# A change to a kernel

A Trainium2 kernel in Tile. Each change is traced through the code before it is run; then its result is given, and at the end why.

## The inputs

From the reference program:

~~~python
D_MODEL = 1024
BATCH = 1
SEQ = 512
DEPTH = 1
HEAD_DIM = 64
N_Q_HEADS = 8
N_KV_HEADS = 2
Q_GROUP = N_Q_HEADS // N_KV_HEADS
ATTN_WIDTH = N_Q_HEADS * HEAD_DIM
KV_WIDTH = N_KV_HEADS * HEAD_DIM
WINDOW = 128
ATTN_BLOCK = 128
ROPE_DIM = HEAD_DIM // 4
ROPE_THETA = 500000.0
N_G_HEADS = 8
G_HEAD_DIM = 64
GMLP_WIDTH = N_G_HEADS * G_HEAD_DIM
CHUNK = 128
MIX_WIDTH = ATTN_WIDTH + GMLP_WIDTH
IN_WIDTH = ATTN_WIDTH + 2 * KV_WIDTH + 2 * GMLP_WIDTH
SPLITS = (ATTN_WIDTH, ATTN_WIDTH + KV_WIDTH, ATTN_WIDTH + 2 * KV_WIDTH,
          ATTN_WIDTH + 2 * KV_WIDTH + GMLP_WIDTH)
N_EXPERTS = 32
TOP_K = 4
D_EXPERT = D_MODEL
SWIGLU_LIMIT = 7.0
SWIGLU_ALPHA = 1.702
EXPERT_BLOCK = 256
LN_EPS = 1e-5
DEEPNORM_ALPHA = (2.0 * DEPTH) ** 0.25
DEEPNORM_BETA = (8.0 * DEPTH) ** -0.25
kernel_name = "hybrid_swa_sink_gmlp_moe_deepnorm"
_first_inputs = setup_inputs
_narrow_inputs = setup_inputs
~~~

The reference program's inputs, by name, type and shape:

~~~text
x: float32 [1, 512, 1024]
positions: int32 [1, 512]
ln_in_g: float32 [1024]
ln_in_b: float32 [1024]
w_in: float32 [1, 1024, 1792]
b_in: float32 [1, 1792]
sinks: float32 [1, 8]
gn_g: float32 [1, 64]
gn_b: float32 [1, 64]
w_s: float32 [1, 8, 128, 128]
b_s: float32 [1, 8, 128]
w_out: float32 [1, 1024, 1024]
b_out: float32 [1, 1024]
ln1_g: float32 [1, 1024]
ln1_b: float32 [1, 1024]
w_router: float32 [1, 1024, 32]
b_router: float32 [1, 32]
w_gate_up: float32 [1, 32, 1024, 2048]
b_gate_up: float32 [1, 32, 2048]
w_down: float32 [1, 32, 1024, 1024]
b_down: float32 [1, 32, 1024]
ln2_g: float32 [1, 1024]
ln2_b: float32 [1, 1024]
~~~

## The kernel

This version passes the check below. Parts that the changes do not touch are left out, as marked.

~~~python
import math
from contextlib import ExitStack, contextmanager
import numpy as np
import concourse.bass as bass
import concourse.tile as tile
from concourse import mybir
from concourse._compat import with_exitstack
from concourse.masks import make_identity
F32 = mybir.dt.float32
F32R = mybir.dt.float32r
BF = mybir.dt.bfloat16
I32 = mybir.dt.int32
# ... lines 13 to 15 left out
OP = mybir.AluOpType
AX = mybir.AxisListType
PSUM = bass.MemoryType.PSUM
P = 128
D = 1024
S = 512
T = S // P
KT = D // P
HD = 64
NQ = 8
NKV = 2
E = 32
# ... lines 28 to 42 left out
INV_FREQ = [float(v) for v in np.float32(500000.0) ** (-np.arange(0, 16, 2, dtype=np.float32) / np.float32(16))]
# ... lines 44 to 57 left out
PLAN = "L SS SS X SS SS X SS SS " + "L " * 13 + "SS SS"
@with_exitstack
def kernel_body(ctx: ExitStack, tc: tile.TileContext, x, pos, gb_in, w_in, b_in, sinks,
# ... lines 61 to 63 left out
    def rows(ap, n):
        return bass.AP(tensor=ap.tensor, offset=ap.offset, ap=[[0, P], [1, n]])
    const = ctx.enter_context(tc.tile_pool(name="const", bufs=1))
    ring = ctx.enter_context(tc.tile_pool(name="ring", bufs=NRING_A, reuse_waits="tile"))
    split = ctx.enter_context(tc.tile_pool(name="split", bufs=NSPLIT))
    dram = ctx.enter_context(tc.tile_pool(name="dram", bufs=1, space=bass.MemoryType.DRAM))
    h1d = dram.tile([S, D], F32, name="h1d")
    keep = ctx.enter_context(tc.tile_pool(name="keep", bufs=1))
    late = ExitStack()
    psp = ExitStack()
    ps = [psp.enter_context(tc.tile_pool(name="psp", bufs=1, space=PSUM))]
    def ps_pair(tag):
        return ps[0].tile([P, 2, 512], F32, name=tag)
    def ps_one():
        return ps[0].tile([P, 512], F32, name="accA", bufs=T)
    def ps_acc():
        return ps[0].tile([P, 2, 512], F32, name="acc", bufs=3)
    def ps_m():
        return ps[0].tile([P, 512], F32, name="misc", bufs=2)
# ... lines 83 to 96 left out
    def in_order():
        traced = nc.cur_bb.bb.instructions
        n = len(traced)
        yield
        for i in traced[n:]:
            if i.engine in last:
                tc.add_manual_dep(i, last[i.engine].name, mybir.DependencyInfo(
                    mybir.DependencyClass.NoSync, mybir.DependencyReason.DATA), reason="in_order")
            last[i.engine] = i
# ... lines 106 to 115 left out
    class Stream:
        def __init__(self):
            self.raw, self.parts, self.taken, self.done = [], {}, 0, 0
        def add(self, raw):
            self.raw.append(raw)
# ... lines 121 to 131 left out
    def neg_rsqrt(pool, dst, src, shape, scale, tag, vec=None):
# ... lines 133 to 135 left out
        vec.tensor_scalar(a, src, scale / 2, EPS / 2, op0=OP.mult, op1=OP.add)
        vec.tensor_scalar(y.bitcast(I32), a.bitcast(I32), -0.5, SEED, op0=OP.mult, op1=OP.add)
# ... lines 138 to 155 left out
    hn = keep.tile([P, T, D], F32, name="hn")
    with ExitStack() as pc:
        def rpool(stack, name, bufs):
            return stack.enter_context(tc.tile_pool(name=name, bufs=bufs, side="right", reuse_waits="tile"))
        pw = rpool(pc, "pw", 1)
        wk = rpool(pc, "wk", 2)
        pi = pc.enter_context(ExitStack())
        pin = rpool(pi, "pin", 1)
        p0 = pi.enter_context(ExitStack())
# ... lines 165 to 168 left out
        post = pst.tile([P, T], I32, name="post")
# ... lines 170 to 174 left out
        raws.append(load_w(win[:, 4:8, 0:512]))
# ... lines 176 to 183 left out
        nc.gpsimd.affine_select(out=mup, in_=ones, pattern=[[-1, P]], compare_op=OP.is_gt, fill=0.0,
# ... lines 185 to 196 left out
        raws.append(raw_kv)
        bin_t = pin.tile([P, 768], F32, name="bin")
        nc.sync.dma_start(out=bin_t, in_=rows(b_in, 768))
        bg_raw = pst.tile([33, D], F32, name="bgr")
        nc.gpsimd.memset(bg_raw, 0.0)
        for p in (0, 32):
            nc.sync.dma_start(out=bg_raw[p:p + 1], in_=bass.AP(tensor=b_in.tensor, offset=b_in.offset + 768,
                                                              ap=[[0, 1], [1, D]]))
# ... lines 205 to 213 left out
        bo = pin.tile([P, D], F32, name="bo")
        nc.sync.dma_start(out=bo, in_=rows(b_out, D))
        wov = w_out.rearrange("o (k p) e -> p (o k) e", p=P)
        gbb = ring_tile([P, 4, 512]).rearrange("p a b -> p (a b)").rearrange("p (a d) -> p a d", d=D)
        for j in range(2):
            nc.sync.dma_start(out=gbb[:, j], in_=bass.AP(tensor=gb_in.tensor, offset=gb_in.offset + j * D,
                                                         ap=[[0, P], [1, D]]))
        for c in (0, 512):
            raws += [load_w(wov[:, 0:4, c:c + 512]), load_w(wov[:, 4:8, c:c + 512])]
        for raw in raws:
            stream.add(raw)
        gbp = ps_m()
# ... lines 226 to 232 left out
        def three(o, t, k, hi, lo, first, last):
            a = tT[:, 0, k, t * P:(t + 1) * P]
            b = tT[:, 1, k, t * P:(t + 1) * P]
            nc.tensor.matmul(o, lhsT=a, rhs=hi, start=first, stop=False)
# ... lines 237 to 239 left out
        def bn(t, j):
            if t not in st:
                st[t] = wk.tile([P, 2, 6], F32, name="st%d" % t, bufs=1)
            nc.vector.bn_stats(st[t][:, j], hn[:, t, j * 512:(j + 1) * 512])
        def norm_in(ts):
            mv = wk.tile([P, len(ts), 2], F32, name="mv%d" % len(ts))
            for j, t in enumerate(ts):
                nc.vector.bn_aggr(mv[:, j], st[t])
            r, b = finish(wk, mv, len(ts))
            for j, t in enumerate(ts):
                nc.vector.tensor_scalar(hn[:, t], hn[:, t], r[:, j:j + 1], b[:, j:j + 1], op0=OP.mult, op1=OP.add)
        def turn_in(ts, q, eng):
# ... lines 252 to 254 left out
            pt = ps_m()
# ... lines 256 to 260 left out
            for i in range(kn):
                k = q * kn + i
                o = pt[:, i * n * P:(i + 1) * n * P]
                if eng == "v":
                    nc.vector.tensor_scalar(hf[:, i], o, gb[:, 0, k:k + 1], gb[:, 1, k:k + 1], op0=OP.mult, op1=OP.add)
# ... lines 266 to 271 left out
        akv = ps_pair("accD").rearrange("p a (b c) -> p (a b) c", c=256)
# ... lines 273 to 285 left out
        def rotary():
# ... lines 287 to 289 left out
            nc.gpsimd.tensor_tensor(ang, posf[:, :, None].to_broadcast([P, T, 8]),
                                    inv[:, None, :].to_broadcast([P, T, 8]), op=OP.mult)
# ... lines 292 to 299 left out
            def rnd(dst, src, scale):
                v.tensor_scalar(dst, src, scale, MAGIC, op0=OP.mult, op1=OP.add)
                v.tensor_scalar(dst, dst, -MAGIC, None, op0=OP.add)
# ... lines 303 to 323 left out
            v.tensor_scalar(trm[:, 1], trm[:, 0], math.pi / 2, None, op0=OP.add)
            v.tensor_scalar(nred[:, 0], trm[:, 1], PIF, None, op0=OP.is_gt)
# ... lines 326 to 328 left out
        with in_order():
            rot = rotary()
            next(rot)
# ... lines 332 to 334 left out
            wq.append(stream.take(0, nc.vector))
            wq.append(stream.take(0, nc.gpsimd))
# ... lines 337 to 340 left out
            next(rot)
# ... lines 342 to 344 left out
            wq.append(stream.take(0, nc.gpsimd))
            wq.append(stream.take(0, nc.gpsimd))
# ... lines 347 to 356 left out
            wkv.append(stream.take(0, nc.gpsimd))
            wkv.append(stream.take(0, nc.gpsimd))
# ... lines 359 to 375 left out
            bg = pin.tile([33, D], F32R, name="bg")
# ... lines 377 to 380 left out
        p0.close()
        pa = pi.enter_context(ExitStack())
# ... lines 383 to 389 left out
        def rope(t0, c0, nh):
            ap = qk[:, t0:t0 + 2, c0:c0 + nh * HD].rearrange("p t (h d) -> p t h d", d=HD)
            sh = [P, 2, nh, 8]
            sb, cb = (sc[:, j, t0:t0 + 2, None, :].to_broadcast(sh) for j in range(2))
            r = pin.tile([P, 4] + sh[1:], F32, name="rp%d" % nh)
# ... lines 395 to 406 left out
        def gating():
# ... lines 408 to 422 left out
            first.extend((acc, parts))
# ... lines 424 to 430 left out
        first = []
        def spatial(g):
            pm = ps_pair("accD").rearrange("p a b -> p (a b)")
# ... lines 434 to 436 left out
            for j in range(4):
                h = 4 * g + j
                gs = gu[:, :, h * HD:(h + 1) * HD]
                nc.vector.scalar_tensor_tensor(gs, pmv[j], bst[:, h:h + 1], gs, op0=OP.add, op1=OP.mult)
        def turn_out(t, k0):
            src = gu if k0 else qk
            pt = ps_m()
            for k in range(4):
                nc.tensor.transpose(pt[:, k * P:(k + 1) * P], src[:, t, k * P:(k + 1) * P], ident)
            pv = pt.rearrange("p (k q) -> p k q", k=4)
            ks, ts = slice(k0, k0 + 4), slice(t * P, (t + 1) * P)
            nc.scalar.copy(out=tT[:, 0, ks, ts], in_=pv)
            nc.vector.tensor_sub(tT[:, 1, ks, ts], pv, tT[:, 0, ks, ts])
        def out_half(t, k, parts=None):
            hi, lo = (parts or first[1])[k % 4 // 2]
            three(first[0][t], t, k, hi[:, k % 2], lo[:, k % 2], k == 0, k == KT - 1)
        fill = gating()
        def run(n):
            for _ in range(n):
                next(fill, None)
# ... lines 457 to 468 left out
        def turn_k(n):
            khf = H[n][0].bitcast(F32)
            pt = ps_m()
# ... lines 472 to 476 left out
        def turn_q(n, g):
            qhf = H[n][1].bitcast(F32)
            pt = ps_m()
# ... lines 480 to 488 left out
        def scores(n, g):
            sp = ps_pair("accD").rearrange("p a b -> p (a b)").rearrange("p (h j) -> p h j", j=256)
# ... lines 491 to 501 left out
        def largest(n, g):
            sp, sb = A[n, g]
            nc.vector.copy_predicated(sb, msel[:, None, :].to_broadcast([P, 4, P]), sp[:, :, P:256])
            sm = att.tile([P, 5, 4], F32, name="sm", bufs=2)
            sk = sink_t[:, g * 4:g * 4 + 4]
            nc.vector.reduce_max(sm[:, 0], sb, axis=AX.X)
# ... lines 508 to 517 left out
        def turn_p(n, g):
            sb, sm = A[n, g]
            pt = ps_m()
# ... lines 521 to 524 left out
            nc.vector.tensor_mul(pcur, ptv, mlow[:, None, :].to_broadcast([P, 4, P]))
            pprv = None
            if n:
                pprv = att.tile([P, 4, P], F32, name="pprv", bufs=2)
                nc.vector.tensor_mul(pprv, ptv, mup[:, None, :].to_broadcast([P, 4, P]))
# ... lines 530 to 532 left out
        def values(n, g):
            pcur, pprv, sm = A[n, g]
            po = ps_m()
# ... lines 536 to 542 left out
        def weighted(n, g):
            po, sm = A.pop((n, g))
            nc.vector.tensor_tensor(qk[:, n, g * 256:(g + 1) * 256].rearrange("p (h d) -> p h d", d=HD),
                                    po[:, 0:256].rearrange("p (h d) -> p h d", d=HD),
                                    sm[:, 4, :, None].to_broadcast([P, 4, HD]), op=OP.mult)
        def gate_norm():
            gm = pin.tile([P, 2, T, NQ], F32, name="gm")
            sq = [gu[:, t:t + 2].rearrange("p t (h d) -> p t h d", d=HD) for t in (0, 2)]
            sh = [P, 2, NQ, HD]
            for t in (0, 2):
                nc.vector.reduce_sum(gm[:, 0, t:t + 2], gvh[:, t:t + 2], axis=AX.X)
                nc.vector.tensor_scalar(gm[:, 0, t:t + 2], gm[:, 0, t:t + 2], 1.0 / HD, None, op0=OP.mult)
                nc.gpsimd.tensor_tensor(gvh[:, t:t + 2], gvh[:, t:t + 2],
                                        gm[:, 0, t:t + 2, :, None].to_broadcast(sh), op=OP.subtract)
# ... lines 557 to 560 left out
            for t in (0, 2):
                nc.vector.reduce_sum(gm[:, 1, t:t + 2], sq[t // 2], axis=AX.X)
            yield
            neg_rsqrt(pin, gm[:, 0], gm[:, 1], [T, NQ], 1.0 / HD, "nr8")
            for t in (0, 2):
                gt = gvh[:, t:t + 2]
                eng = nc.gpsimd if t == 0 else nc.vector
                eng.tensor_tensor(gt, gt, gm[:, 0, t:t + 2, :, None].to_broadcast(sh), op=OP.mult)
                nc.gpsimd.tensor_mul(gt, gt, gng[:, None, None, :].to_broadcast(sh))
                nc.gpsimd.tensor_add(gt, gt, gnb[:, None, None, :].to_broadcast(sh))
# ... lines 571 to 581 left out
        def slot(i):
# ... lines 583 to 600 left out
            if i in (4, 5):
                next(gn)
# ... lines 603 to 607 left out
        with in_order():
# ... lines 609 to 637 left out
            for i in range(2 * T + 1):
                slot(i)
                if i < 3:
                    next(res, None)
                elif i in (3, 5):
                    next(gn)
                elif i > 5:
                    next(res, None)
# ... lines 646 to 657 left out
        pa.close()
        pi.close()
        rt = ctx.enter_context(tc.tile_pool(name="rt", bufs=1, reuse_waits="tile"))
        ring_b = late.enter_context(tc.tile_pool(name="ringb", bufs=NRING_B, reuse_waits="tile"))
        rings.append((ring_b, NRING_B))
        wk2 = rpool(pc, "wk2", 2)
        l1 = [wk2.tile([P, D], F32, name="bc") for _ in range(2)]
        nc.sync.dma_start(out=l1[0], in_=rows(ln1_g, D))
        nc.sync.dma_start(out=l1[1], in_=rows(ln1_b, D))
# ... lines 667 to 679 left out
                           allow_small_or_imprecise_dtypes=True)
        prow = rt.tile([P, 1], F32, name="prow")
        iota(prow, 1, cm=1)
        ie = rt.tile([P, E], F32, name="ie")
        iota(ie, E)
        slot1 = rt.tile([P, 2 * P], F32, name="slot1")
        nc.gpsimd.memset(slot1[:, 192:256], -1.0)
        iota(slot1[:, 0:192], 192, base=1)
        itok = rt.tile([P, S], F32, name="itok")
        iota(itok, S)
        oneb = rt.tile([P, P], BF, name="oneb")
        nc.gpsimd.memset(oneb, 1.0)
        before = rt.tile([P, P], BF, name="before")
        nc.gpsimd.affine_select(out=before, in_=oneb, pattern=[[1, P]], compare_op=OP.is_gt, fill=0.0,
                                base=0, channel_multiplier=-1)
        mhalf = rt.tile([P, 2, P], F32, name="mhalf")
        nc.gpsimd.memset(mhalf, 1.0)
        nc.gpsimd.memset(mhalf[:, 1, 64:P], 0.0)
        base = rt.tile([P, E], F32, name="base")
        nc.vector.tensor_scalar(base, ie, -1.0, float(E - 1), op0=OP.mult, op1=OP.add)
        nc.vector.memset(base[:, 0:1], 1.0e6)
        tmpc = rt.tile([P, 4], F32, name="tmpc")
        nc.vector.tensor_copy(tmpc[:, 0:1], prow)
        for j in range(1, 4):
            nc.vector.tensor_scalar(tmpc[:, 3:4], prow, float(j * E), float(-E), op0=OP.is_ge, op1=OP.mult)
            nc.vector.tensor_add(tmpc[:, 0:1], tmpc[:, 0:1], tmpc[:, 3:4])
        nc.vector.tensor_scalar(tmpc[:, 1:2], tmpc[:, 0:1], 0.0, 1.0e6 - (E - 1), op0=OP.is_equal, op1=OP.mult)
        nc.vector.tensor_scalar(tmpc[:, 2:3], tmpc[:, 0:1], -1.0, float(E - 1), op0=OP.mult, op1=OP.add)
        nc.vector.tensor_add(tmpc[:, 2:3], tmpc[:, 2:3], tmpc[:, 1:2])
        zro = rt.tile([P, E], F32, name="zro")
# ... lines 710 to 719 stand in the diff
            nc.gpsimd.tensor_copy(two[j * E:(j + 1) * E], ident[j * E:(j + 1) * E, j * E:(j + 1) * E])
        bt = rt.tile([P, D], F32R, name="bt")
        braw = wk2.tile([P, D], F32, name="braw", bufs=1)
        for j in range(4):
            nc.sync.dma_start(out=braw[j * E:(j + 1) * E], in_=b_gu[0, :, j // 2 * D:j // 2 * D + D])
# ... lines 725 to 730 stand in the diff
            pt = ps_m()
            nc.tensor.transpose(pt[:, 0:KT], lb, ident[0:KT, 0:KT])
            lbT = wk2.tile([P, KT], F32, name="lbT", bufs=1)
            nc.vector.tensor_copy(lbT, pt[:, 0:KT])
            yield
            pt = ps_m()
            for k in range(KT):
                nc.tensor.matmul(pt[0:1, 0:E], lhsT=lbT[:, k:k + 1], rhs=wr[:, k], start=k == 0, stop=k == KT - 1)
            row = wk2.tile([1, E], F32, name="row", bufs=1)
            nc.vector.tensor_copy(row, pt[0:1, 0:E])
            yield
            pt = ps_m()
            nc.tensor.matmul(pt[:, 0:E], lhsT=mhalf[0:1, 0], rhs=row, start=True, stop=True)
            nc.vector.tensor_add(brt, brt, pt[:, 0:E])
            yield
        Q, L = {}, {}
        def second(t, ks):
            if t not in L:
                L[t] = ps_one() if t else ps_pair("accD")[:, 0]
            for k in ks:
                hi, lo = sp2[2 + k // 2]
                three(L[t], t, k, hi[:, k % 2], lo[:, k % 2], k == 0, k == KT - 1)
        def add(t, c):
            if t not in Q:
                Q[t] = wk2.tile([P, 4], F32, name="q1")
            h = hn[:, t, c * 512:(c + 1) * 512]
            a = L[t] if c else first[0][t]
            nc.vector.scalar_tensor_tensor(h, a, 1.0, h, op0=OP.mult, op1=OP.add, accum_out=Q[t][:, c:c + 1])
        def center(t):
            q = Q[t]
            nc.vector.tensor_scalar(q[:, 2:3], q[:, 0:1], q[:, 1:2], -1.0 / D, op0=OP.add, op1=OP.mult)
            junk = wk2.tile([P, D], BF, name="junk", bufs=1)
            nc.scalar.activation(junk, hn[:, t], AF.Square, bias=q[:, 2:3], scale=1.0, accum_out=q[:, 3:4])
            gm = L[t, "g"] = wk2.tile([P, D], F32, name="gm", bufs=1)
            for c in range(2):
                cs = slice(c * 512, c * 512 + 512)
                nc.vector.scalar_tensor_tensor(gm[:, cs], hn[:, t, cs], q[:, 2:3], l1[0][:, cs], op0=OP.add, op1=OP.mult)
            neg_rsqrt(wk, q[:, 3:4], q[:, 3:4], [1], 1.0 / D, "nr1", nc.gpsimd if t < T - 1 else nc.vector)
        def turn_h(t):
            hT = L[t, "h"] = hidden()
            for c in range(2):
                pt = ps_m()
                for j in range(4):
                    k = c * 4 + j
                    nc.tensor.transpose(pt[:, j * P:(j + 1) * P], L[t, "g"][:, k * P:(k + 1) * P], ident)
                pv = pt.rearrange("p (k q) -> p k q", k=4)
                ks = slice(c * 4, c * 4 + 4)
                nc.scalar.copy(out=hT[:, ks, 0], in_=pv)
                nc.vector.tensor_sub(hT[:, ks, 1], pv, hT[:, ks, 0])
        def logits(t):
            hT, pl = L[t, "h"], L[t]
            for k in range(KT):
                nc.tensor.matmul(pl[0:2 * E, 0:2 * P], lhsT=wrh[:, k].rearrange("p a e -> p (a e)"), rhs=hT[:, k],
                                 start=k == 0, stop=k == KT - 1)
            lt = wk.tile([2 * E, 2 * P], F32, name="lt")
            nc.scalar.copy(out=lt, in_=pl[0:2 * E, 0:2 * P])
            L[t, "t"] = lt
        def gather_logits(t):
            lt = L[t, "t"]
            pl = L[t, "l"] = ps_m()
            for j in range(2):
                nc.tensor.matmul(pl[:, 0:E], lhsT=lt[:, j * P:(j + 1) * P], rhs=two, start=j == 0, stop=j == 1)
        def scaled(t):
            r, g = Q[t][:, 3:4], L[t, "g"]
            if t < T - 1:
                nc.scalar.activation(hn[:, t], g, AF.Copy, scale=r)
                nc.gpsimd.tensor_add(hn[:, t], hn[:, t], l1[1])
            else:
                for c in range(2):
                    cs = slice(c * 512, (c + 1) * 512)
                    nc.vector.scalar_tensor_tensor(hn[:, t, cs], g[:, cs], r, l1[1][:, cs], op0=OP.mult, op1=OP.add)
            (nc.gpsimd if t < T - 1 else nc.scalar).dma_start(out=h1d[t * P:(t + 1) * P, :], in_=hn[:, t])
        def route(t):
            lg = wk.tile([P, E], F32, name="lg")
# ... lines 805 to 825 stand in the diff
                if t < T:
# ... lines 827 to 840 stand in the diff
                    second(t, range(3, 5))
                if t == 0:
                    next(rb)
# ... lines 844 to 851 stand in the diff
                    next(rb)
                if t < T:
# ... lines 854 to 865 stand in the diff
    nx, nl, ns = words.count("X"), words.count("L"), 2 * words.count("SS")
    assert words[0] == "L" and nx + nl + ns == E
    nxt = {"X": 1, "L": 1 + nx, "SS": nx + nl}
    steps = []
    for i, w in enumerate(words):
        if i == 0:
            steps.append((0, "L", 0))
        elif w == "SS":
            steps += [(nxt[w], "S", 0), (nxt[w] + 1, "S", 1)]
            nxt[w] += 2
        else:
            steps.append((nxt[w], w, 0))
            nxt[w] += 1
# ... lines 879 to 897 stand in the diff
    order = keep.tile([1, E], I32, name="order")
    over = keep.tile([1, E + 1], I32, name="over")
    god = dram.tile([P, T, E], F32, name="god")
    def routing():
        nc.vector.tensor_copy(M2[:, :, 1:4], M2[:, :, 0:1].to_broadcast([P, T, 3, E]))
        pc_ = ps_m()
        for t in range(T):
            nc.tensor.matmul(pc_[:, 0:1], lhsT=M2[:, t].rearrange("p a e -> p (a e)"), rhs=oneb[:, 0:1],
                             start=t == 0, stop=t == T - 1)
        pr_ = ps_m()
        for t in range(T):
            nc.tensor.matmul(pr_[:, 0:E], lhsT=oneb, rhs=M2[:, t, 0], start=t == 0, stop=t == T - 1)
        cc = moe.tile([P, 2], F32, name="cc")
        nc.vector.tensor_copy(cc[:, 0:1], pc_[:, 0:1])
        nc.vector.scalar_tensor_tensor(cc[:, 1:2], cc[:, 0:1], float(E), tmpc[:, 2:3], op0=OP.mult, op1=OP.add)
        rowk = moe.tile([P, E], F32, name="rowk")
        nc.vector.scalar_tensor_tensor(rowk, pr_[:, 0:E], float(E), base, op0=OP.mult, op1=OP.add)
        nc.vector.tensor_scalar(rowk, rowk, cc[:, 1:2], None, op0=OP.is_gt)
        nc.vector.reduce_sum(cc[:, 0:1], rowk, axis=AX.X)
        nc.vector.tensor_scalar(perm, ie, cc[:, 0:1], None, op0=OP.is_equal)
        nc.vector.tensor_copy(permr, perm[0:E])
        po_ = ps_m()
        nc.tensor.matmul(po_[0:1, 0:E], lhsT=prow[0:E], rhs=perm[0:E], start=True, stop=True)
        nc.vector.tensor_copy(order, po_[0:1, 0:E])
    def tables():
        trt = mw.tile([E, 3, S], F32R, name="y")
        for j in range(3):
            pg = ps_m()
            for t in range(T):
                nc.tensor.transpose(pg[0:E, t * P:(t + 1) * P], tabf[:, j, t], ident)
            nc.vector.tensor_copy(trt[:, j], pg[0:E])
            yield
        pg = ps_m()
# ... lines 931 to 934 left out
        pv = pg[:, 0:3 * T * E].rearrange("p (j t e) -> p j t e", j=3, t=T)
        nc.vector.tensor_copy(vpos, pv[:, 0])
        for j in range(2):
            nc.vector.tensor_copy(aux[:, :, :, 1 + j], pv[:, 1 + j])
        yield
        capr = mw.tile([P, E], F32, name="capr", bufs=1)
# ... lines 941 to 944 left out
        gover = mw.tile([P, T, E], F32, name="sh", bufs=1)
        nc.vector.tensor_tensor(gover, vpos, capr[:, None, :].to_broadcast([P, T, E]), op=OP.is_gt)
        ovs = mw.tile([P, E], F32, name="capr2", bufs=1)
        nc.vector.reduce_sum(ovs, gover.rearrange("p t e -> p e t"), axis=AX.X)
        pg = ps_m()
        nc.tensor.matmul(pg[0:1, 0:E], lhsT=slot1[:, 0:1], rhs=ovs, start=True, stop=True)
        nc.vector.tensor_copy(over[:, 0:E], pg[0:1, 0:E])
        ovt = mw.tile([1, 1], F32, name="ovt", bufs=1)
        nc.vector.reduce_sum(ovt, pg[0:1, 0:E], axis=AX.X)
        nc.vector.tensor_copy(over[:, E:E + 1], ovt)
        gsum = mw.tile([P, T, E], F32, name="oh", bufs=1)
        nc.gpsimd.tensor_add(gsum, aux.bitcast(F32)[:, :, :, 1], aux.bitcast(F32)[:, :, :, 2])
# ... lines 957 to 959 left out
    def residual():
        wdn = mw.tile([3 * E, S], F32R, name="sh", bufs=1)
        braw = mw.tile([3 * E, D], F32, name="sg")
        for j in range(3):
            nc.gpsimd.dma_start(out=braw[j * E:(j + 1) * E], in_=b_dn[0])
        bdn = mw.tile([3 * E, D], F32R, name="y")
        nc.scalar.copy(out=bdn, in_=braw)
        nc.vector.tensor_sub(bdn[E:E2], braw[E:E2], bdn[E:E2])
        gl = mw.tile([P, T, 3, E], F32, name="oh", bufs=1)
        for j, a in enumerate((1, 1, 2)):
            nc.gpsimd.tensor_copy(gl[:, :, j], tabf[:, a])
        pg = ps_m()
# ... lines 972 to 974 left out
        for t in range(T):
            for c in range(2):
                pg = ps_m()
                nc.tensor.matmul(pg, lhsT=wdn[:, t * P:(t + 1) * P], rhs=bdn[:, c * 512:(c + 1) * 512],
                                 start=True, stop=True)
                h = hn[:, t, c * 512:(c + 1) * 512]
                nc.vector.scalar_tensor_tensor(h, h, ALPHA, pg, op0=OP.mult, op1=OP.add)
                yield
    guv = w_gu.rearrange("o e (k p q) (g c j) -> o e k p q c g j", p=P, q=2, g=2, c=2)
    dnv = w_dn.rearrange("o e (k p q) d -> o e k p (q d)", p=P, q=2)
    regs = {}
    def expert(i):
        r = steps[i][0]
        if i == 0:
            return 0
        if r not in regs:
            regs[r] = nc.sync.value_load(order[0:1, r:r + 1], min_val=0, max_val=E - 1)
        return regs[r]
    def fetch(i, j):
        e = expert(i)
        raw = ring_tile([P, 4, 512])
        sel = e if i == 0 else bass.ds(e, 1)
        if j < 8:
            c, k = divmod(j, 4)
            src = guv[0, e, k, :, :, c] if i == 0 else guv[0, sel, k, :, :, c].rearrange("o p q g j -> p (o q) g j")
            nc.sync.dma_start(out=raw.rearrange("p (q g) j -> p q g j", g=2), in_=src)
        else:
            src = dnv[0, e, j - 8] if i == 0 else dnv[0, sel, j - 8].rearrange("o p n -> p (o n)")
            nc.sync.dma_start(out=raw.rearrange("p a b -> p (a b)"), in_=src)
        stream.add(raw)
    def fetch_cols(i, c):
        raw = ring_tile([P, 4, 512])
        for j in range(2):
# ... lines 1008 to 1030 stand in the diff
        for q in range(P // wq):
            h = slice(q * wq, q * wq + wq)
            nc.vector.tensor_copy(sl[h, 0:3], pa[h, 4 * q:4 * q + 3])
        nc.vector.tensor_add(sl[:, 1:2], sl[:, 1:2], sl[:, 2:3])
        nc.vector.tensor_copy(idx, sl[:, 0:1])
        SL[u] = sl
        xg = mw.tile([P, D], F32, name="xg", bufs=1)
        nc.gpsimd.indirect_dma_start(out=xg, out_offset=None, in_=h1d,
                                     in_offset=bass.IndirectOffsetOnAxis(ap=idx[:, :1], axis=0))
        XG[u] = xg
        yield
    def prep_t(u):
        pair = u[2]
        xg = XG.pop(u)
        xT = mw.tile([P, KT, 2, P], F32R, name="xT")
        XT[u] = xT
        for c in range(2):
            pt = ps_m()
            for j in range(4):
                k = c * 4 + j
                nc.tensor.transpose(pt[:, j * P:(j + 1) * P], pick(xg, k), ident)
            split_pair(xT, c, pt, pair)
            yield
    def pick(ap, k):
        a = (k // 2) * 2 * P + k % 2
        return ap[:, a:a + 2 * P - 1:2]
    def split_pair(dst, c, pt, pair):
        ks = slice(c * 4, c * 4 + 4)
        if pair:
            pv = pt.rearrange("p (k m s) -> p k m s", k=4, m=2)
            dv = dst[:, ks].rearrange("p k m (a s) -> p k m a s", a=2)
            nc.scalar.copy(out=dv[:, :, :, 0], in_=pv)
            nc.vector.tensor_sub(dv[:, :, :, 1], pv, dv[:, :, :, 0])
        else:
            pv = pt.rearrange("p (k s) -> p k s", k=4)
            nc.scalar.copy(out=dst[:, ks, 0], in_=pv)
            nc.vector.tensor_sub(dst[:, ks, 1], pv, dst[:, ks, 0])
    def scatter(u):
        sh = mw.tile([P, S], F32R, name="sh", bufs=1)
        nc.vector.tensor_scalar(sh, itok, SL[u][:, 0:1], None, op0=OP.is_equal)
        y = YH[u]
        n = 64 if u[2] and u[1] else P
        for t in range(T):
            for c in range(2):
                pt = ps_m()
                for a in range(2):
                    nc.tensor.matmul(pt, lhsT=sh[0:n, t * P:(t + 1) * P], rhs=y[0:n, a, c], start=a == 0, stop=a == 1)
# ... lines 1078 to 1082 left out
    def pump():
        clock[0] += 1
        for ent in side:
            if ent[1] <= clock[0]:
                try:
                    ent[1] = clock[0] + (next(ent[0]) or 0)
                except StopIteration:
                    side.remove(ent)
                    return pump()
                return
    def drain(g):
        for _ in g:
            pass
    def drain_all():
        while side:
            drain(side.pop(0)[0])
    def chain(gs):
        for g in gs:
            yield from g
    def units(i):
        r, w, m = steps[i]
        if w == "X":
            return [(r, 0, False), (r, P, True)]
        if w == "L":
            return [(r, 0, False)]
        return [(r - m, 0, True)]
    def mms(outs, src, pair, hs, ls, first, last):
        for o, h, l in zip(outs, hs, ls):
            st = src[0]
            nc.tensor.matmul(o, lhsT=st, rhs=h, start=first, stop=False)
            nc.tensor.matmul(o, lhsT=st, rhs=l, start=False, stop=last and pair)
# ... lines 1114 to 1124 stand in the diff
    for i in range(NS):
        seq.append((i, "A"))
        if i:
            seq.append((i - 1, "D1"))
        seq += [(i, "B"), (i, "D0")]
    seq.append((NS - 1, "D1"))
    span = {"A": range(0, 4), "B": range(4, 8), "D0": range(8, 10), "D1": range(10, 12)}
    todo = [(i, j) for i, ph in seq for j in span[ph]]
    def fetch_next():
        if todo:
            i, j = todo.pop(0)
            if i < NS - 1 or j < 10:
                fetch(i, j)
            else:
                fetch_cols(i, j - 10)
    for _ in range(12):
        fetch_next()
    state = {}
    def begin(i):
        r, w, m = steps[i]
        us = units(i)
        sels = {}
        for pair in sorted({u[2] for u in us}):
            sels[pair] = mw.tile([P, P], F32R, name="sel%d" % pair, bufs=1)
            nc.vector.tensor_scalar(sels[pair], mhalf[:, int(pair)], perm[:, r:r + 1], None, op0=OP.mult)
        state[i] = dict(us=us, sels=sels, pend=[], hT={}, dn=None)
    groups = []
    for i in range(NS):
        groups += [u for u in units(i) if u not in groups]
    def load_group(u):
        n = groups.index(u)
        if u not in XG:
            yield from prep(u)
            yield 6
        yield from prep_t(u)
        if n + 1 < len(groups):
            yield from prep(groups[n + 1])
    def plan_prep(i, ph):
# ... lines 1163 to 1168 left out
        if ph == "A" and w != "X":
            side.insert(1 if i == 0 else 0, [load_group(nu[0]), 0])
        if ph == "D0":
            if w == "X":
                side.insert(0, [load_group(nu[0]), 0])
            if w1 == "X":
                side.insert(0, [load_group(nu[1]), 0])
    def swiglu(i, accs, c):
        r, w, m = steps[i]
        st = state[i]
        for u, acc in zip(st["us"], accs):
            pair = u[2]
            n_ = 64 if pair else P
            g = mw.tile([P, 2, 512], F32, name="sg")
# ... lines 1183 to 1191 left out
            nc.vector.scalar_tensor_tensor(g[0:n_, 1], g[0:n_, 1], 1.0, g[0:n_, 0], op0=OP.add, op1=OP.mult)
            def tr(u=u, g=g, pair=pair, n_=n_):
                pt = ps_m()
                for j in range(4):
                    nc.tensor.transpose(pt[:, j * n_:(j + 1) * n_], pick(g[0:n_, 1], j), ident[0:n_, 0:n_])
                pv = pt[:, 0:4 * n_].rearrange("p (k s) -> p k s", k=4)
                d = [mw.tile([P, 4, P], F32R, name="hT%d" % c, bufs=3) for _ in range(1 if pair else 2)]
                st["hT"][u, c] = d
                hi, lo = (d[0][:, :, 0:64], d[0][:, :, 64:128]) if pair else d
                nc.scalar.copy(out=hi, in_=pv)
                nc.vector.tensor_sub(lo, pv, hi)
            st["pend"].append(tr)
    def phase_up(i, c):
# ... lines 1205 to 1212 left out
        for k in range(KT):
# ... lines 1214 to 1216 left out
            for u, a in zip(st["us"], accs):
                mms([a[:, 0], a[:, 1]], [XT[u][:, k, m if u[2] else j] for j in range(2)], u[2], [hi[:, 0], hi[:, 1]], [lo[:, 0], lo[:, 1]],
# ... lines 1219 to 1228 left out
    def phase_down(i, half):
# ... lines 1230 to 1233 left out
        if half == 0:
            st["dn"] = [ps_acc() for _ in st["us"]]
            if i == NS - 1:
                st["dn"].append(ps_acc())
# ... lines 1238 to 1247 left out
    def settle(left=0):
        while len(scat) > left:
            ent = scat.pop(0)
            if ent in side:
                side.remove(ent)
                drain(ent[0])
    def output(i, u, a, y, c, end=False):
        m = steps[i][2]
        h = slice(0, P)
        if u[2]:
            h, o = slice(m * 64, m * 64 + 64), slice(64 - m * 64, 128 - m * 64)
            if end:
                ys = mw.tile([P, 1, 512], F32, name="sg")
            else:
                ys = mw.tile([P, 1, 512], F32, name="ys", bufs=1)
# ... lines 1263 to 1265 left out
        gcol = SL[u][h, 1:2]
        nc.scalar.activation(y[h, 0, c], a[h], AF.Copy, scale=gcol)
        nc.vector.scalar_tensor_tensor(y[h, 1, c], a[h], gcol, y[h, 0, c], op0=OP.mult, op1=OP.subtract)
    def y_tile(i, u):
        if steps[i][1:] != ("S", 1):
            settle(1)
            YH[u] = mw.tile([P, 2, 2, 512], F32R, name="y")
        return YH[u]
    def outputs(i):
        for u, a in zip(state[i]["us"], state[i]["dn"]):
# ... lines 1276 to 1278 left out
            if steps[i][1:] != ("S", 0):
                scat.append([scatter(u), 0])
                side.append(scat[-1])
        state.pop(i - 1, None)
    ov = out.rearrange("o (t p) d -> p (o t) d", p=P)
    def norm_params():
        gb2 = ring.tile([P, 4, 512], F32, name="raw").rearrange("p a b -> p (a b)").rearrange("p (a d) -> p a d", d=D)
        nc.sync.dma_start(out=gb2[:, 0], in_=rows(ln2_g, D))
        nc.sync.dma_start(out=gb2[:, 1], in_=rows(ln2_b, D))
        nc.gpsimd.tensor_scalar(gb2[:, 0], gb2[:, 0], -1.0, None, op0=OP.mult)
        return gb2
    def norm_out(sums, gb2):
        q = rt.tile([P, 2, T], F32, name="q2")
        zs = [ring.tile([P, 4, 512], F32, name="raw") for _ in range(2)]
        z = [zs[t // 2].rearrange("p a b -> p (a b)")[:, t % 2 * D:t % 2 * D + D] for t in range(T)]
        for t in range(T):
            m = q[:, 0, t:t + 1]
            nc.vector.tensor_scalar(m, sums[:, t, 0:1], sums[:, t, 1:2], -1.0 / D, op0=OP.add, op1=OP.mult)
            junk = ps_acc().rearrange("p a b -> p (a b)")
            nc.scalar.activation(junk, hn[:, t], AF.Square, bias=m, scale=1.0, accum_out=q[:, 1, t:t + 1])
        for ts in ((0, 1), (2, 3)):
            for t in ts:
                if t:
                    nc.vector.scalar_tensor_tensor(z[t], hn[:, t], q[:, 0, t:t + 1], gb2[:, 0], op0=OP.add, op1=OP.mult)
            r = q[:, 1, ts[0]:ts[0] + 2]
            neg_rsqrt(rt, r, r, [2], 1.0 / D, "nrz")
# ... lines 1305 to 1309 left out
        for t in (1, 2, 3):
            nc.vector.scalar_tensor_tensor(z[t], z[t], q[:, 1, t:t + 1], gb2[:, 1], op0=OP.mult, op1=OP.add)
            nc.sync.dma_start(out=ov[:, t], in_=z[t])
        nc.vector.tensor_add(z[0][:, 512:D], z[0][:, 512:D], gb2[:, 1, 512:D])
        nc.scalar.dma_start(out=ov[:, 0], in_=z[0])
    def ending():
# ... lines 1316 to 1322 left out
        sh = mw.tile([P, S], F32R, name="sh", bufs=1)
        nc.vector.tensor_scalar(sh, itok, SL[u][:, 0:1], None, op0=OP.is_equal)
        acc, y = st["dn"], y_tile(i, u)
        n = 64 if u[2] and u[1] else P
        sums = rt.tile([P, T, 2], F32, name="sum2")
        def place(t, c):
            pt = ps_m()
            for j in range(2):
                nc.tensor.matmul(pt, lhsT=sh[0:n, t * P:(t + 1) * P], rhs=y[0:n, j, c], start=j == 0, stop=j == 1)
            h = hn[:, t, c * 512:(c + 1) * 512]
            nc.vector.scalar_tensor_tensor(h, pt, 1.0, h, op0=OP.mult, op1=OP.add, accum_out=sums[:, t, c:c + 1])
# ... lines 1334 to 1345 left out
    for i, ph in seq:
# ... lines 1347 to 1359 left out
        if ph == "D0":
            left = [e for e in side if e not in scat]
            for ent in left:
                side.remove(ent)
                drain(ent[0])
        if ph == "D1":
            outputs(i)
    late.close()
    rings[:] = rings[:1]
    some = nc.values_load(over[0:1, E:E + 1], min_val=0, max_val=S * TOPK)
    with tc.If(some > 0), ExitStack() as po:
        ob = po.enter_context(tc.tile_pool(name="ob", bufs=1))
        ow = po.enter_context(tc.tile_pool(name="ow", bufs=2))
        xa = ob.tile([P, 2, KT, S], F32R, name="xa")
        ha = ob.tile([P, 2, KT, S], F32R, name="ha")
        for t in range(T):
            xt = ow.tile([P, D], F32, name="xt")
            nc.sync.dma_start(out=xt, in_=h1d[t * P:(t + 1) * P, :])
            for k in range(KT):
                pt = ps_m()
# ... lines 1380 to 1384 left out
        with tc.For_i(0, E, 1) as rv:
            more = nc.values_load(over[0:1, bass.ds(rv, 1)], min_val=0, max_val=S)
            with tc.If(more > 0):
                ev = nc.sync.value_load(order[0:1, bass.ds(rv, 1)], min_val=0, max_val=E - 1)
                gcol = ow.tile([P, T], F32, name="gcol")
                nc.sync.dma_start(out=gcol, in_=god[:, :, bass.ds(rv, 1)].rearrange("p t o -> p (t o)"))
# ... lines 1391 to 1403 left out
                for c in range(4):
                    br = ow.tile([P, 2, 256], F32, name="br")
                    nc.sync.dma_start(out=br, in_=b_gu[0, bass.ds(ev, 1)].rearrange("o (g c j) -> o g c j", g=2, c=4)[
                        :, :, c].to_broadcast([P, 2, 256]))
                    accs = [ps_acc(), ps_acc()]
                    for k in range(KT):
                        dense(xa, c, k, gun[0, bass.ds(ev, 1), k, :, :, c].rearrange("o p g j -> p (o g) j"), accs)
                    for t in range(T):
# ... lines 1412 to 1416 left out
                        nc.vector.scalar_tensor_tensor(g[:, 1], g[:, 1], 1.0, g[:, 0], op0=OP.add, op1=OP.mult)
                        pt = ps_m()
                        for j in range(2):
                            nc.tensor.transpose(pt[:, j * P:(j + 1) * P], g[:, 1, j * P:(j + 1) * P], ident)
                        pv = pt[:, 0:256].rearrange("p (k q) -> p k q", k=2)
                        ks, ts = slice(2 * c, 2 * c + 2), slice(t * P, (t + 1) * P)
                        nc.scalar.copy(out=ha[:, 0, ks, ts], in_=pv)
                        nc.vector.tensor_sub(ha[:, 1, ks, ts], pv, ha[:, 0, ks, ts])
                for c in range(2):
                    accs = [ps_acc(), ps_acc()]
                    for k in range(KT):
                        dense(ha, c, k, dnn[0, bass.ds(ev, 1), k, :, c].rearrange("o p j -> p o j"), accs)
                    for t in range(T):
                        h = hn[:, t, c * 512:(c + 1) * 512]
                        nc.vector.scalar_tensor_tensor(h, accs[t // 2][:, t % 2], gcol[:, t:t + 1], h,
                                                       op0=OP.mult, op1=OP.add)
        sums = ob.tile([P, T, 2], F32, name="sums")
        nc.vector.reduce_sum(sums, hn.rearrange("p t (c d) -> p t c d", c=2), axis=AX.X)
        norm_out(sums, norm_params())
_OUT = (1, 512, 1024)
# ... lines 1437 to 1448 left out
def kernel(**inputs):
# ... lines 1450 to 1453 left out
    for name, a in _layout(inputs).items():
        arrays[f"in_{name}_dram"] = a
        args.append(nc.dram_tensor(f"in_{name}_dram", a.shape, mybir.dt.from_np(a.dtype), kind="ExternalInput").ap())
    args.append(nc.dram_tensor("out_0_dram", _OUT, F32, kind="ExternalOutput").ap())
# ... lines 1458 to 1461 left out
~~~

## The check

Each version is built for the chip and then run in the instruction-level simulator with its race detector on. The run must end, and the outputs must be finite and agree with the reference within bounds. A version can fail by a data race, a semaphore race, a deadlock, NaN or inf, wrong values, a read of memory that it has not written, or a refusal by the build. The simulator fills memory that was never written with NaN and refuses most reads of bytes that still belong to an earlier tile. Tile gives a tile its slot at its first write; tiles of one tag take their slots in the order in which the code first writes them, while other ready work may be reordered; a deadlock over slots is found when the kernel is built. The race detector takes semaphore waits and drains, with what follows from them, as order. Queue order serves between TensorE's matmuls and transposes, except in the row-tile case below; on another engine it does not order a compute instruction's write after an earlier compute instruction's read, whatever the distance. It also counts as data races, when nothing orders them, two engines on one PSUM bank and 32-partition quadrant, reads included; two matmuls from different row tiles of one tiling mode into one bank and quadrant; and two Pool instructions in which different Q7 cores both read or both write the same 16 partitions, the cores being counted from each operand's start partition. A wait on an engine's compute instruction covers its earlier compute instructions. Most reads of SBUF or PSUM bytes last written under another tensor's name are refused, padding included.

## Change 1, to the kernel above

~~~diff
--- before.py
+++ after.py
@@ -710,10 +710,12 @@
         nc.gpsimd.memset(zro, 0.0)
         aux = rt.tile([P, T, E, 4], F32R, name="aux")
         aux0 = rt.tile([P, T, 4], F32R, name="aux0")
+        tok = rt.tile([P, T, 2], F32R, name="tok")
         for t in range(T):
             nc.vector.tensor_copy(aux[:, t, :, 3], zro)
             nc.vector.tensor_scalar(aux[:, t, :, 0], zro, prow, float(t * P), op0=OP.add, op1=OP.add)
             nc.vector.tensor_copy(aux0[:, t, 3:4], zro[:, 0:1])
+            nc.vector.tensor_scalar(tok[:, t], zro[:, 0:2], prow, float(t * P), op0=OP.add, op1=OP.add)
             nc.vector.tensor_scalar(aux0[:, t, 0:1], zro[:, 0:1], prow, float(t * P), op0=OP.add, op1=OP.add)
         two = wk2.tile([2 * E, E], F32, name="two", bufs=1)
         for j in range(2):
@@ -725,6 +727,7 @@
         sp2 = [stream.take(5 - q) for q in range(6)]
         G = keep.tile([P, T, E], F32, name="G")
         M2 = rt.tile([P, T, 4, E], BF, name="M2")
+        M2f = rt.tile([P, T, E], F32, name="M2f")
         def hidden():
             return wk2.tile([P, KT, 2, P], F32R, name="hT", bufs=1)
         def router_bias():
@@ -805,21 +808,35 @@
             nc.vector.scalar_tensor_tensor(lg, L[t, "l"][:, 0:E], Q[t][:, 3:4], brt, op0=OP.mult, op1=OP.add)
             m8 = wk.tile([P, 8], F32, name="m8")
             i8 = wk.tile([P, 8], U32, name="i8")
-            tk = wk.tile([P, 4, 4], F32, name="tk")
+            tk = rt.tile([P, 4, 4], F32, name="tk%d" % (t % 2))
             nc.vector.max(out=m8, in_=lg)
             nc.vector.tensor_scalar(tk[:, 2, 0:1], m8[:, 0:1], -1.0, None, op0=OP.mult)
             nc.scalar.activation(tk[:, 1], m8[:, 0:4], AF.Exp, bias=tk[:, 2, 0:1], scale=1.0,
                                  accum_out=tk[:, 2, 1:2])
             nc.vector.max_index(i8, m8, lg)
             nc.vector.tensor_copy(tk[:, 0], i8[:, 0:4])
-            eq = wk.tile([P, 4, E], F32, name="eq")
-            for j in range(4):
-                nc.vector.tensor_scalar(eq[:, j], ie, tk[:, 0, j:j + 1], tk[:, 1, j:j + 1],
-                                        op0=OP.is_equal, op1=OP.mult)
+            eq = rt.tile([P, 4, E], F32, name="eq%d" % (t % 2))
+            sh = [P, 4, E]
+            nc.vector.tensor_tensor(eq, ie[:, None, :].to_broadcast(sh), tk[:, 0, :, None].to_broadcast(sh), op=OP.is_equal)
+            nc.vector.reduce_sum(M2f[:, t], eq.rearrange("p j e -> p e j"), axis=AX.X)
+            nc.vector.tensor_copy(M2[:, t, 0], M2f[:, t])
+            L[t, "k"] = tk, eq
+        def gates(t):
+            tk, eq = L[t, "k"]
+            sh = [P, 4, E]
+            nc.vector.tensor_tensor(eq, eq, tk[:, 1, :, None].to_broadcast(sh), op=OP.mult)
             nc.vector.reduce_sum(G[:, t], eq.rearrange("p j e -> p e j"), axis=AX.X)
-            nc.vector.tensor_scalar(M2[:, t, 0], G[:, t], 0.0, None, op0=OP.is_gt)
             nc.vector.reciprocal(tk[:, 2, 2:3], tk[:, 2, 1:2])
             nc.vector.tensor_scalar(G[:, t], G[:, t], tk[:, 2, 2:3], None, op0=OP.mult)
+        pp = []
+        def places(t):
+            if not pp:
+                pp.append(ps_pair("accD")[:, 0])
+            o = pp[0][:, t * E:(t + 1) * E]
+            for u in range(t):
+                nc.tensor.matmul(o, lhsT=oneb, rhs=M2[:, u, 0], start=u == 0, stop=False)
+        def place_own(t):
+            nc.tensor.matmul(pp[0][:, t * E:(t + 1) * E], lhsT=before, rhs=M2[:, t, 0], start=t == 0, stop=True)
         rb = router_bias()
         with in_order():
             for t in range(T + 1):
@@ -827,14 +844,17 @@
                     for k in range(4, KT):
                         out_half(t, k, sp2)
                     add(t, 0)
+                if t == T:
+                    for u in range(T):
+                        places(u)
+                        if u < T - 1:
+                            place_own(u)
                 if t:
                     turn_h(t - 1)
                 if t < T:
                     second(t, range(0, 3))
                 if t:
                     logits(t - 1)
-                if 0 < t < T:
-                    scaled(t - 1)
                 if t == 0:
                     next(rb)
                 if t < T:
@@ -844,8 +864,8 @@
                 if t:
                     gather_logits(t - 1)
                     route(t - 1)
-                if t == T:
-                    scaled(t - 1)
+                if 1 < t <= T:
+                    gates(t - 2)
                 if t < T:
                     second(t, range(5, 7))
                 if t == 0:
@@ -854,12 +874,12 @@
                     second(t, range(7, 8))
                     add(t, 1)
                     center(t)
+                if 0 < t < T:
+                    scaled(t - 1)
                 if t == 1:
                     nc.scalar.copy(out=bt, in_=braw)
                     for j in (1, 3):
                         nc.gpsimd.tensor_sub(bt[j * E:(j + 1) * E], braw[j * E:(j + 1) * E], bt[j * E:(j + 1) * E])
-    psp.close()
-    ps[0] = ctx.enter_context(tc.tile_pool(name="ps", bufs=1, space=PSUM, reuse_waits="tile"))
     moe = late.enter_context(tc.tile_pool(name="moe", bufs=1, reuse_waits="tile"))
     mw = late.enter_context(tc.tile_pool(name="mw", bufs=2, reuse_waits="tile"))
     words = plan.split()
@@ -879,19 +899,34 @@
     cap = [0] * E
     for r, w, _ in steps:
         cap[r] = {"X": 192, "L": 128, "S": 64}[w]
-    pp = ps_m()
-    for t in range(T):
-        o = pp[:, t * E:(t + 1) * E]
-        nc.tensor.matmul(o, lhsT=before, rhs=M2[:, t, 0], start=True, stop=t == 0)
-        for u in range(t):
-            nc.tensor.matmul(o, lhsT=oneb, rhs=M2[:, u, 0], start=False, stop=u == t - 1)
+    XT, XG, SL, YH = {}, {}, {}, {}
+    u0 = (0, 0, False)
     tab = moe.tile([P, 3, T, E], F32R, name="tab")
     tabf = tab.bitcast(F32)
-    nc.vector.scalar_tensor_tensor(tab[:, 0], pp[:, 0:T * E].rearrange("p (t e) -> p t e", e=E), 1.0, M2[:, :, 0],
-                                   op0=OP.add, op1=OP.mult)
+    oh0 = rt.tile([P, T, P], F32R, name="oh0")
+    with in_order():
+        place_own(T - 1)
+        pv = pp[0][:, 0:T * E].rearrange("p (t e) -> p t e", e=E)
+        v0 = rt.tile([P, T], F32, name="v0")
+        nc.vector.scalar_tensor_tensor(v0, pv[:, :, 0], 1.0, M2f[:, :, 0], op0=OP.add, op1=OP.mult)
+        for t in range(T):
+            nc.vector.tensor_scalar(oh0[:, t], slot1[:, 0:P], v0[:, t:t + 1], None, op0=OP.is_equal)
+        pi0 = ps_m()
+        for t in range(T):
+            nc.tensor.matmul(pi0[:, 0:2], lhsT=oh0[:, t], rhs=tok[:, t], start=t == 0, stop=t == T - 1)
+        idx0 = rt.tile([P, 1], I32, name="idx0")
+        nc.vector.tensor_copy(idx0, pi0[:, 0:1])
+        xg0 = rt.tile([P, D], F32, name="xg0")
+        nc.gpsimd.indirect_dma_start(out=xg0, out_offset=None, in_=h1d,
+                                     in_offset=bass.IndirectOffsetOnAxis(ap=idx0[:, :1], axis=0))
+        XG[u0] = xg0
+        gates(T - 1)
+        nc.vector.scalar_tensor_tensor(tab[:, 0], pv, 1.0, M2f, op0=OP.add, op1=OP.mult)
     nc.vector.tensor_copy(tab[:, 1], G)
     nc.vector.tensor_sub(tab[:, 2], G, tab[:, 1])
     nc.vector.tensor_copy(aux0[:, :, 1:3], tabf[:, 1:3, :, 0].rearrange("p a t -> p t a"))
+    psp.close()
+    ps[0] = ctx.enter_context(tc.tile_pool(name="ps", bufs=1, space=PSUM, reuse_waits="tile"))
     vpos = moe.tile([P, T, E], F32, name="vpos")
     perm = moe.tile([P, E], F32, name="perm")
     permr = moe.tile([E, E], F32R, name="permr")
@@ -1008,23 +1043,20 @@
             src = dnv[0, bass.ds(expert(i), 1), 2 + j].rearrange("o p (q d) -> p (o q) d", q=2)
             nc.sync.dma_start(out=raw[:, 2 * j:2 * j + 2], in_=src[:, :, c * 512:(c + 1) * 512])
         stream.add(raw)
-    XT, XG, SL, YH = {}, {}, {}, {}
     def prep(u):
         r, off, pair = u
-        first = u == (0, 0, False)
         oh = mw.tile([P, T, P], F32R, name="oh", bufs=1)
         wq = 64 if pair and not off else P
         for q in range(P // wq):
             for t in range(T):
                 nc.vector.tensor_scalar(oh[:, t, q * wq:(q + 1) * wq], slot1[:, off:off + wq],
-                                        tabf[:, 0, t, 0:1] if first else vpos[:, t, r + q:r + q + 1], None,
-                                        op0=OP.is_equal)
+                                        vpos[:, t, r + q:r + q + 1], None, op0=OP.is_equal)
         yield
         pa = ps_m()
         na = 4 * (P // wq)
         for t in range(T):
             nc.tensor.matmul(pa[:, 0:na], lhsT=oh[:, t],
-                             rhs=aux0[:, t] if first else aux[:, t, r:r + na // 4].rearrange("p r a -> p (r a)"),
+                             rhs=aux[:, t, r:r + na // 4].rearrange("p r a -> p (r a)"),
                              start=t == 0, stop=t == T - 1)
         sl = mw.tile([P, 4], F32, name="sl", bufs=5)
         idx = mw.tile([P, 1], I32, name="idx", bufs=2)
@@ -1114,11 +1146,14 @@
         if not pair:
             for o, h in zip(outs, hs):
                 nc.tensor.matmul(o, lhsT=src[1], rhs=h, start=False, stop=last)
-    first = prep((0, 0, False))
-    next(first)
-    next(first)
     routing()
-    drain(prep_t((0, 0, False)))
+    pa0 = ps_m()
+    for t in range(T):
+        nc.tensor.matmul(pa0[:, 0:4], lhsT=oh0[:, t], rhs=aux0[:, t], start=t == 0, stop=t == T - 1)
+    SL[u0] = mw.tile([P, 4], F32, name="sl", bufs=5)
+    nc.vector.tensor_copy(SL[u0][:, 0:3], pa0[:, 0:3])
+    nc.vector.tensor_add(SL[u0][:, 1:2], SL[u0][:, 1:2], SL[u0][:, 2:3])
+    drain(prep_t(u0))
     side += [[tables(), 0], [residual(), 0]]
     NS = len(steps)
     seq = []
~~~

### Trace

1. The diff, hunk by hunk.
- Hunk 710: adds `tok` [P, T, 2] F32R in `rt`, written per t from `zro`, `prow`.
- Hunk 725: adds `M2f` [P, T, E] F32 in `rt`.
- Hunk 805: `tk` and `eq` move from `wk` to `rt` under tags "tk0/1" and "eq0/1". `route` now builds a 0/1 `eq`, `M2f` and `M2`. New `gates(t)` forms `G`. New `places`/`place_own` write PSUM tag "accD".
- Hunk 827: at t == T, `places(u)` and `place_own(u)` are added; the call `scaled(t - 1)` under `0 < t < T` goes.
- Hunk 844: `if t == T: scaled(t - 1)` becomes `if 1 < t <= T: gates(t - 2)`.
- Hunk 854: `if 0 < t < T: scaled(t - 1)` is added after `center(t)`; `psp.close()` and the "ps" pool go from here.
- Hunk 879: a second `in_order()` block makes `v0`, `oh0`, `pi0`, `idx0`, `xg0`, the gather from `h1d`, `gates(T - 1)` and `tab[:, 0]`; `psp.close()` lands after it.
- Hunk 1008: `prep` loses its `first` case.
- Hunk 1114: expert 0's `SL[u0]` comes from `oh0` and `aux0`; then `prep_t(u0)`.

2. `tok`: `zro[:, 0:2]` plus `prow` plus t*128 gives token numbers 0 to 511 in both columns. `zro` is memset before the loop and `prow` is iota-filled. All 8 values per partition are written before `rhs=tok[:, t]` reads them. Both operands of that matmul are F32R. This closes.

3. Are `tk` and `eq` overwritten before `gates` reads them? At t=1, `route(0)` writes tk0. At t=2, `route(1)` writes tk1 and then `gates(0)` reads tk0. At t=3, `route(2)` takes tk0 again, after `gates(0)` in code order, and `gates(1)` follows. At t=4, `route(3)` takes tk1 after `gates(1)`, and `gates(2)` follows. `gates(3)` runs in the second block. Each gates call has its own tile still live, and each `G[:, t]` is written by one gates call, before `tensor_copy(tab[:, 1], G)`.

4. Does `M2` keep its meaning? Formerly it was `G > 0`; now it is the sum over four one-hot rows, thus 1 at each of four distinct indices. `max_index` fills `i8` before `tk[:, 0]` is copied. The bf16 copy of 0/1 is exact. Same selection.

5. The accumulation groups in "accD" share one bank. `place_own(0)`: start=True, columns 0:32. `places(1)`: u=0 starts, columns 32:64; `place_own(1)` adds. `places(2)`: u=0 starts, u=1 adds, and `place_own(2)` adds. `places(3)`: u=0 starts, u=1 and u=2 add. The closing `place_own(3)` comes later with start=False. The Trainium skill's PSUM page says a first matmul clears bits over the whole bank, not the data. Each group's own matmuls are consecutive between clears, and the last group sees no later start in that bank before its addend. Finished columns keep their data. The sums are right.

6. Is M2 ready for `places`? At t=4 the matmuls read M2 for t=0,1,2, and `route(2)` ran at t=3. `place_own(3)` reads M2[:, 3] after `route(3)` at t=4. The slot "accD" was held by `L[0]`, whose last reader is the copy in `logits(0)` at t=1, so it is free by t=4.

7. Pool change: `pp[0]` and `pi0` belong to `psp`, and their last printed readers (`tab[:, 0]` and `idx0`) precede `psp.close()`. The banks used are accA 4, accD 2, misc 2: 8. The later pool has acc 6 plus misc 2: 8. Fits.

8. SBUF growth in `rt`: 32 + 512 + 128 + 1024 + 2048 + 16 + 4 + 4096 = 7860 bytes per partition before padding, less about 1.1 KiB returned from `wk` during the router. NRING_A, NRING_B and other sizes are in lines left out, so the total cannot be formed.

9. The calls of `scaled` by hand. T is 4 and the loop is `for t in range(T + 1)`, so t = 0..4. Old code: `0 < t < T` gives t = 1, 2, 3, thus scaled(0), scaled(1), scaled(2); `t == T` gives scaled(3). New code: t = 1, 2, 3 again, thus scaled(0), scaled(1), scaled(2). At t = 4 the condition `0 < t < T` is false, and the old t == T branch now reads `gates(t - 2)`. Does scaled(3) occur elsewhere?

10. The loop covers old lines 826 to 865. Hunks 827 to 840, 844 to 851 (with neighbours) and 854 to 865, with the printed lines 840 to 843, account for all of it. The second `in_order` block shows `gates(T - 1)` but no `scaled(T - 1)`. The branch `if t < T - 1 ... else` inside `scaled`, which serves only t = 3, has no caller left on any printed line.

11. Consequence in memory. `scaled(t)` holds the only printed write to `h1d`: `dma_start(out=h1d[t * P:(t + 1) * P, :], in_=hn[:, t])`. Rows 0 to 383 are written; rows 384 to 511 are not. The name `h1d` is a DRAM tile made once at the top, with no other printed writer. Tile orders the gather after the three DMAs that exist; no wait can supply the fourth.

12. First reader: `nc.gpsimd.indirect_dma_start(out=xg0, ..., in_=h1d, ...)` with `idx0`. The indices are the tokens that chose expert 0, from `v0` over all four t. 512 tokens times 4 choices over 32 experts averages 64 tokens per expert, about 16 of them in t = 3. Slots not used give index 0, which is written. So expert 0's gather will take rows from 384 to 511 except by remote chance, and the later `prep` gathers for other experts, or the unconditional read in the overflow part, reach them also. `prep_t(u0)` then transposes `xg0` on the tensor engine.

13. Further effect: `hn[:, 3]` also stays at the pre-normalised sum from `add`, so even without the gather the last 128 output rows would be off in `residual()`, which multiplies `hn` by ALPHA.

14. The gather's remaining pieces: `idx0` is I32 from PSUM by a vector copy, legal. `XG[u0]` is popped by `prep_t`. `SL[u0][:, 0:3]` is filled, and columns 0 and 1 are what later steps read. These close.

15. Weighing. The accumulation groups, tag reuse and PSUM pool handover hold; the space total stays unknown. The missing scaled(3) is certain on every schedule, and the earliest event is the expert 0 gather reading `h1d` rows 384 to 511 that nothing wrote, filled with NaN by the simulator. The forecast is a read of memory never written; NaN spreading onward and wrong rows would be later faces of the same fault.

Verdict before the run: it reads memory that it has not written, or goes out of bounds (chance of passing: 4 in 100).

### Result

The version produced NaN or inf.

~~~text
NonfiniteError: h1d_66 has 10240 nan elements, 7.8125% of the runs that the gather moves
~~~

## Trying a fix

Steps 9 to 12 found it: `scaled(3)` has no caller. Ten gathered tokens lie in the unwritten rows of `h1d`: 10 * 1024 = 10240 elements, 10/128 = 7.8125%. The call belongs inside the loop, where `gm` and `l1` in `wk2` still live; it also mends step 13's `hn[:, 3]`.

~~~diff
--- before.py
+++ after.py
@@ -875,5 +875,5 @@
                     add(t, 1)
                     center(t)
-                if 0 < t < T:
+                if t:
                     scaled(t - 1)
                 if t == 1:
~~~

With `if t:` the loop calls `scaled` for 0, 1, 2 and 3, so all 512 rows of `h1d` have a writer ahead of the gather, and Tile makes the gather wait for them. At t = 4 no later `center` claims `gm`, so no slot cycle arises, and no tile is added. The remaining risk is a later fault hidden by the NaN, in the PSUM handover or expert 0's tables; both look sound on the printed lines. Chance of passing: 88 in 100.

The patched version passed the check.

The run confirms that `if t:` lets the kernel pass; the patched version was not run on a chip. The patch cures the fault: `scaled(3)` runs. At t = 4 its vector work stands behind `gates(2)`; a branch right after `route(t - 1)`, its former place, would put it ahead. The early gather stays as the change set it. The cure of `hn[:, 3]` was not tested alone.

## Why change 1 failed

The rule is the check's own: memory that was never written holds NaN, and Tile can order a gather only behind stores that the code makes. Before the change the separate branch `if t == T: scaled(t - 1)` protected the last tile, because the loop runs one trip past the data and `0 < t < T` stops short of it.

A chip would be harmed too, by the code: the gather would take whatever DRAM held, and `hn[:, 3]` would enter `residual()` without its scale and bias (not run).

The trace in hindsight. The forecast named the right fault, though the result is filed as NaN or inf rather than as a read of unwritten memory. Steps 9 to 12 decided it.

Step 12 is false in "the unconditional read in the overflow part": that read of `h1d` stands under `tc.If(some > 0)`. Its "about 16 of them in t = 3" was an average; the gather that the message reports had 10. Step 10 lets the loop run to old line 865, but it ends at 860: the lines after it are `psp.close()`, the pools and `words`. Its conclusion does not change.

The sums hold on recount: 7860 bytes before padding in step 8, 8 banks in step 7. Step 8 left the space total open because sizes are left out; the patched version, with the same allocations, shows that it builds. In the patched version the added call also writes the scaled `hn[:, 3]` of step 13.

To carry over. When a call inside a loop that runs one trip past the data is moved, or one of its branches is replaced, list the indices it receives on every trip before and after, above all the last. Then check that all the memory its writes fill is still written before anything reads it.
